# Padded row pitch for the high/low split operand buffers (z, h, y) in SBUF

A Trainium2 kernel in raw Bass, reviewed for correctness before it was run.

## The reference

~~~python
import jax, jax.numpy as jnp
from jax import lax
import numpy as np
D_MODEL = 1024
BATCH = 1
SEQ = 256
DEPTH = 2
GRID_W = 64
CTX_LEN = 256
EPS = 1e-6
D_FF = 2816
LRU_WIDTH = 512
LRU_HEADS = 8
LRU_HEAD_DIM = LRU_WIDTH // LRU_HEADS
CONV_WIDTH = 4
CONV_LEFT = 2
RG_C = 8.0
MLP_GROUPS = 4
MLP_GROUP_DIM = 128
MLP_WIDTH = MLP_GROUPS * MLP_GROUP_DIM
CHUNK = 128
ROWS_PER_CHUNK = CHUNK // GRID_W
MIX_WIDTH = LRU_WIDTH + MLP_WIDTH
IN_PROJ_WIDTH = 2 * LRU_WIDTH + 2 * MLP_WIDTH
N_MOD = 9
kernel_name = "hybrid_rglru_chunkmlp_macaron_dit"
def rmsnorm(x, g):
    x32 = x.astype(jnp.float32)
    y = x32 * lax.rsqrt(jnp.mean(x32 * x32, axis=-1, keepdims=True) + EPS)
    return (y * g.astype(jnp.float32)).astype(x.dtype)
def layernorm(x, g):
    x32 = x.astype(jnp.float32)
    mu = jnp.mean(x32, axis=-1, keepdims=True)
    xc = x32 - mu
    y = xc * lax.rsqrt(jnp.mean(xc * xc, axis=-1, keepdims=True) + EPS)
    return (y * g.astype(jnp.float32)).astype(x.dtype)
def modulate(z, shift, scale):
    return z * (1.0 + scale) + shift
def swiglu(z, w_in, w_out):
    gate, up = jnp.split(z @ w_in, 2, axis=-1)
    return (jax.nn.silu(gate) * up) @ w_out
def short_conv(x, w, b):
    n = x.shape[1]
    xp = jnp.pad(x, ((0, 0), (CONV_LEFT, CONV_WIDTH - 1 - CONV_LEFT), (0, 0)))
    y = b
    for k in range(CONV_WIDTH):
        y = y + xp[:, k:k + n] * w[k]
    return y
def rglru_coeffs(xc, w_r, b_r, w_i, b_i, lam):
    bsz, n, _ = xc.shape
    xh = xc.reshape(bsz, n, LRU_HEADS, LRU_HEAD_DIM)
    r = jax.nn.sigmoid(jnp.einsum("bnhd,hde->bnhe", xh, w_r).reshape(bsz, n, LRU_WIDTH) + b_r)
    i = jax.nn.sigmoid(jnp.einsum("bnhd,hde->bnhe", xh, w_i).reshape(bsz, n, LRU_WIDTH) + b_i)
    log_a = (-RG_C * r * jax.nn.softplus(-lam)).astype(jnp.float32)
    a = jnp.exp(log_a)
    b = jnp.sqrt(-jnp.expm1(2.0 * log_a)) * (i * xc).astype(jnp.float32)
    return a, b
def _combine(left, right):
    a_l, b_l = left
    a_r, b_r = right
    return a_l * a_r, a_r * b_l + b_r
def linear_scan(a, b, h0, reverse):
    a_cum, h = lax.associative_scan(_combine, (a, b), reverse=reverse, axis=1)
    return h + a_cum * h0[:, None, :]
def lru_scans(xl, conv_w, conv_b, w_r, b_r, w_i, b_i, lam, h0_f, h0_b):
    xc = short_conv(xl, conv_w, conv_b)
    a_f, b_f = rglru_coeffs(xc, w_r[0], b_r[0], w_i[0], b_i[0], lam[0])
    h_f = linear_scan(a_f, b_f, h0_f, reverse=False)
    a_b, b_b = rglru_coeffs(xc, w_r[1], b_r[1], w_i[1], b_i[1], lam[1])
    h_b = linear_scan(a_b, b_b, h0_b, reverse=True)
    return h_f, h_b
def spatial_gating(u, v, norm_g, w_s, b_s, n_chunks):
    bsz = v.shape[0]
    v = layernorm(v, norm_g)
    vc = v.reshape(bsz, n_chunks, CHUNK, MLP_GROUPS, MLP_GROUP_DIM)
    z = jnp.einsum("gpq,bnqgc->bnpgc", w_s, vc) + b_s.T[None, None, :, :, None]
    return u * z.reshape(u.shape)
def mix_out(p, h_f, h_b, sgu_norm_g, sgu_w, sgu_b, w_out, n_chunks):
    gl = p[..., LRU_WIDTH:2 * LRU_WIDTH]
    u = p[..., 2 * LRU_WIDTH:2 * LRU_WIDTH + MLP_WIDTH]
    v = p[..., 2 * LRU_WIDTH + MLP_WIDTH:]
    y_lru = (h_f + h_b).astype(p.dtype) * jax.nn.gelu(gl)
    y_sgu = spatial_gating(u, v, sgu_norm_g, sgu_w, sgu_b, n_chunks)
    return jnp.concatenate([y_lru, y_sgu], axis=-1) @ w_out
def setup_inputs(seed: int = 0) -> dict:
    key = jax.random.key(seed)
    ks = jax.random.split(key, 32)
    f32 = jnp.float32
    def nrm(k, shape, s):
        return jax.random.normal(k, shape, f32) * s
    def gain(k, shape):
        return 1.0 + 0.02 * jax.random.normal(k, shape, f32)
    u = jax.random.uniform(ks[20], (DEPTH, 2, LRU_WIDTH), f32, minval=0.9, maxval=0.999)
    a0 = u ** (1.0 / RG_C)
    lru_lambda = jnp.log(a0) - jnp.log1p(-a0)
    return {
        "x": nrm(ks[0], (BATCH, SEQ, D_MODEL), 1.0),
        "c": nrm(ks[1], (BATCH, D_MODEL), 1.0),
        "ctx": nrm(ks[2], (BATCH, CTX_LEN, D_MODEL), 1.0),
        "c_ctx": nrm(ks[3], (D_MODEL,), 1.0),
        "w_ada": nrm(ks[4], (DEPTH, D_MODEL, N_MOD * D_MODEL), 0.5 * D_MODEL ** -0.5),
        "b_ada": nrm(ks[5], (DEPTH, N_MOD * D_MODEL), 0.02),
        "ffn1_norm_g": gain(ks[6], (DEPTH, D_MODEL)),
        "ffn1_w_in": nrm(ks[7], (DEPTH, D_MODEL, 2 * D_FF), D_MODEL ** -0.5),
        "ffn1_w_out": nrm(ks[8], (DEPTH, D_FF, D_MODEL), D_FF ** -0.5),
        "mix_norm_g": gain(ks[9], (DEPTH, D_MODEL)),
        "w_in_mix": nrm(ks[10], (DEPTH, D_MODEL, IN_PROJ_WIDTH), D_MODEL ** -0.5),
        "lru_conv_w": nrm(ks[11], (DEPTH, CONV_WIDTH, LRU_WIDTH), CONV_WIDTH ** -0.5),
        "lru_conv_b": nrm(ks[12], (DEPTH, LRU_WIDTH), 0.02),
        "lru_w_r": nrm(ks[13], (DEPTH, 2, LRU_HEADS, LRU_HEAD_DIM, LRU_HEAD_DIM), LRU_HEAD_DIM ** -0.5),
        "lru_b_r": nrm(ks[14], (DEPTH, 2, LRU_WIDTH), 0.02),
        "lru_w_i": nrm(ks[15], (DEPTH, 2, LRU_HEADS, LRU_HEAD_DIM, LRU_HEAD_DIM), LRU_HEAD_DIM ** -0.5),
        "lru_b_i": nrm(ks[16], (DEPTH, 2, LRU_WIDTH), 0.02),
        "lru_lambda": lru_lambda,
        "sgu_norm_g": gain(ks[17], (DEPTH, MLP_WIDTH)),
        "sgu_w": nrm(ks[18], (DEPTH, MLP_GROUPS, CHUNK, CHUNK), CHUNK ** -0.5),
        "sgu_b": nrm(ks[19], (DEPTH, MLP_GROUPS, CHUNK), 0.02),
        "w_out_mix": nrm(ks[21], (DEPTH, MIX_WIDTH, D_MODEL), MIX_WIDTH ** -0.5),
        "ffn2_norm_g": gain(ks[22], (DEPTH, D_MODEL)),
        "ffn2_w_in": nrm(ks[23], (DEPTH, D_MODEL, 2 * D_FF), D_MODEL ** -0.5),
        "ffn2_w_out": nrm(ks[24], (DEPTH, D_FF, D_MODEL), D_FF ** -0.5),
        "final_norm_g": gain(ks[25], (D_MODEL,)),
    }
def reference(x, c, ctx, c_ctx, w_ada, b_ada, ffn1_norm_g, ffn1_w_in, ffn1_w_out,
              mix_norm_g, w_in_mix, lru_conv_w, lru_conv_b, lru_w_r, lru_b_r, lru_w_i,
              lru_b_i, lru_lambda, sgu_norm_g, sgu_w, sgu_b, w_out_mix,
              ffn2_norm_g, ffn2_w_in, ffn2_w_out, final_norm_g):
    bsz, n_lat, _ = x.shape
    rows = n_lat // GRID_W
    n_chunks_lat = rows // ROWS_PER_CHUNK
    n_chunks_ctx = CTX_LEN // CHUNK
    zeros_state = jnp.zeros((bsz, LRU_WIDTH), jnp.float32)
    sc = jax.nn.silu(c)
    scc = jax.nn.silu(c_ctx)[None, :]
    h, hc = x, ctx
    for l in range(DEPTH):
        last = l == DEPTH - 1
        m = jnp.split((sc @ w_ada[l] + b_ada[l])[:, None, :], N_MOD, axis=-1)
        mc = jnp.split((scc @ w_ada[l] + b_ada[l])[:, None, :], N_MOD, axis=-1)
        h = h + 0.5 * m[2] * swiglu(modulate(rmsnorm(h, ffn1_norm_g[l]), m[0], m[1]),
                                    ffn1_w_in[l], ffn1_w_out[l])
        hc = hc + 0.5 * mc[2] * swiglu(modulate(rmsnorm(hc, ffn1_norm_g[l]), mc[0], mc[1]),
                                       ffn1_w_in[l], ffn1_w_out[l])
        lru_p = (lru_conv_w[l], lru_conv_b[l], lru_w_r[l], lru_b_r[l],
                 lru_w_i[l], lru_b_i[l], lru_lambda[l])
        zc = modulate(rmsnorm(hc, mix_norm_g[l]), mc[3], mc[4])
        if not last:
            pc = zc @ w_in_mix[l]
            hf_c, hb_c = lru_scans(pc[..., :LRU_WIDTH], *lru_p, zeros_state, zeros_state)
            hc = hc + mc[5] * mix_out(pc, hf_c, hb_c, sgu_norm_g[l], sgu_w[l], sgu_b[l],
                                      w_out_mix[l], n_chunks_ctx)
        else:
            hf_c, hb_c = lru_scans(zc @ w_in_mix[l][:, :LRU_WIDTH], *lru_p,
                                   zeros_state, zeros_state)
        z = modulate(rmsnorm(h, mix_norm_g[l]), m[3], m[4])
        p = z @ w_in_mix[l]
        hf, hb = lru_scans(p[..., :LRU_WIDTH], *lru_p, hf_c[:, -1], hb_c[:, 0])
        h = h + m[5] * mix_out(p, hf, hb, sgu_norm_g[l], sgu_w[l], sgu_b[l],
                               w_out_mix[l], n_chunks_lat)
        h = h + 0.5 * m[8] * swiglu(modulate(rmsnorm(h, ffn2_norm_g[l]), m[6], m[7]),
                                    ffn2_w_in[l], ffn2_w_out[l])
        if not last:
            hc = hc + 0.5 * mc[8] * swiglu(modulate(rmsnorm(hc, ffn2_norm_g[l]), mc[6], mc[7]),
                                           ffn2_w_in[l], ffn2_w_out[l])
    return rmsnorm(h, final_norm_g)
_drawn_inputs = setup_inputs
def setup_inputs(seed=0):
    import zlib
    import numpy as np
    out = dict(_drawn_inputs(seed))
    spreads = {}
    factors = {'ffn1_norm_g': 8.0,
     'mix_norm_g': 3.915,
     'lru_b_r': 37.353,
     'lru_b_i': 32.555,
     'sgu_norm_g': 8.0,
     'sgu_b': 8.0,
     'ffn2_norm_g': 8.0,
     'final_norm_g': 7.949,
     'lru_conv_b': 3.174}
    for name, (base, spread) in spreads.items():
        noise = np.random.default_rng([zlib.crc32(name.encode()), seed]).standard_normal(out[name].shape)
        drawn = base * np.exp(spread * noise) if base else spread * noise
        out[name] = __import__('jax').numpy.asarray(drawn.astype(out[name].dtype))
    for name, factor in factors.items():
        out[name] = (out[name] * factor).astype(out[name].dtype)
    return out
~~~

## The kernel before

This version passed the check below.

Parts that the change does not touch are left out, as marked.

~~~python
from contextlib import ExitStack
import numpy as np
import concourse.bass as bass
from concourse import mybir
F32 = mybir.dt.float32
F32R = mybir.dt.float32r
ACT = mybir.ActivationFunctionType
ALU = mybir.AluOpType
AX_X = mybir.AxisListType.X
P = 128
D = 1024
KD = D // P
SEQ = 256
T = 512
DFF = 2816
KF = DFF // P
DEPTH = 2
LT = 4
NMOD = 9
EPS = 1e-6
RING = 4
SLOT = 8 * P
UP_SLOTS = 2 * KF
DOWN_SLOTS = 24
IN_SLOTS = 16
OUT_SLOTS = 8
LAYER_SLOTS = 2 * (UP_SLOTS + DOWN_SLOTS) + IN_SLOTS + OUT_SLOTS
SLOTS = DEPTH * LAYER_SLOTS
ADA_ORDER = [(0, 2), (0, 3), (0, 4), (0, 6), (0, 7), (0, 5), (0, 8), (1, 0), (1, 1), (1, 3),
             (1, 2), (1, 4), (1, 6), (1, 7), (1, 5), (1, 8)]
assert sorted(ADA_ORDER) == [(l, m) for l in range(DEPTH) for m in range(NMOD)][2:]
RING_MODS = {(0, 0): 5, (0, 1): 3, (1, 0): 3, (1, 1): 0}
Y_ORDER = (4, 0, 1, 5, 2, 3, 6, 7)
Y_POOL = 6
SIDE = 2
HEAD_SIDE = 4
MIX_HI_DVE = range(4, 16)
HALF = D // 2
ADA_RING = 2
C_CVEC = 0
C_BADA = C_CVEC + KD * 2
C_GAIN = C_BADA + DEPTH * NMOD * KD
C_CONV = C_GAIN + (DEPTH * 3 + 1) * KD
C_BR = C_CONV + DEPTH * 5 * LT
C_BI = C_BR + DEPTH * 2 * LT
C_LAM = C_BI + DEPTH * 2 * LT
C_SGU = C_LAM + DEPTH * 2 * LT
N_PAR = C_SGU + DEPTH * LT
def schedule():
    at, slot, mod, ring, ffn, tile = {}, 0, 0, 0, 0, 0
    for l in range(DEPTH):
        for i, part in enumerate(("ffn0", "mix", "ffn1")):
            n = 3 * l + i
            if n:
                at["norm", n] = dict(mod=mod)
                mod += 1
            if part == "mix":
                at[l, "in"] = dict(slot=slot)
                slot += IN_SLOTS
                at[l, "out"] = dict(slot=slot, tile=tile)
                slot += OUT_SLOTS
            else:
                f = int(part[3])
                mods = RING_MODS[l, f]
                at[l, "up", f] = dict(slot=slot, mod=mod, ring=ring, ffn=ffn, mods=mods)
                slot += UP_SLOTS
                mod += mods
                ring += mods
                at[l, "down", f] = dict(slot=slot, ffn=ffn, tile=tile)
                slot += DOWN_SLOTS
                ffn += 1
            tile += KD
    assert slot == SLOTS and mod == len(ADA_ORDER)
    return at
AT = schedule()
def build(nc, x_t, params, head_w, ada_w, weights, gate_w, sgu_w, sgu_b, out):
    with ExitStack() as ctx:
        def sb(name, shape, dt=F32, scope=ctx):
            return scope.enter_context(nc.sbuf_tensor(name, shape, dt))
        def sem(name):
            return ctx.enter_context(nc.semaphore(name))
        res = sb("res", [P, KD, T])
        with ExitStack() as ada_scope:
            ada_z = sb("ada_z", [P, KD, SLOT], F32, ada_scope)
        z_hi = sb("z_hi", [P, KD, T], F32R)
        z_lo = sb("z_lo", [P, KD, T], F32R)
        raw = sb("raw", [P, RING, SLOT])
        w_hi = sb("w_hi", [P, RING, SLOT], F32R)
        w_lo = sb("w_lo", [P, RING, SLOT], F32R)
        ada_raw = sb("ada_raw", [P, ADA_RING, HALF])
        ada_acc = sb("ada_acc", [P, 2, HALF])
        sel = sb("sel", [P, 2, 32])
        ada_turned = sb("ada_turned", [P, KD, 32])
        scr = sb("scr", [P, 3, T])
        mods = sb("mods", [P, DEPTH * NMOD * KD, 2])
        n_gain = sb("n_gain", [P, DEPTH * 3, KD, 2])
        n_shift = sb("n_shift", [P, DEPTH * 3, KD, 2])
        gates = sb("gates", [P, DEPTH * 3, KD, 2])
        par = sb("par", [P, N_PAR])
        c_cols = sb("c_cols", [P, KD, 32])
        ident = sb("ident", [P, P])
        ones = sb("ones", [P, P])
        lam_t = sb("lam_t", [P, 6, DEPTH * 2 * LT])
        half_b = sb("half_b", [P, 2, DEPTH * 2 * LT])
        tok = sb("tok", [P, 4])
        tokr = sb("tokr", [P, 4])
        mhalf = sb("mhalf", [P, 4])
        bn6 = sb("bn6", [P, 4, 6])
        bn2 = sb("bn2", [P, 4, 2])
        with ExitStack() as head_scope:
            ada_head = sb("ada_head", [P, KD, KD * 2 * P], F32, head_scope)
            head_sq = sb("head_sq", [P, KD, T], F32, head_scope)
        with ExitStack() as ffn_scope:
            h_hi = sb("h_hi", [P, KF, T], F32R, ffn_scope)
            h_lo = sb("h_lo", [P, KF, T], F32R, ffn_scope)
        with ExitStack() as y_scope:
            y_hi = sb("y_hi", [P, KD, T], F32R, y_scope)
            y_lo = sb("y_lo", [P, KD, T], F32R, y_scope)
        l_s = sb("l_s", [P, 4, T])
        l_q = sb("l_q", [P, 4, T])
        l_bx = sb("l_bx", [P, 4, T])
        l_a = sb("l_a", [P, 4, T])
        y_lru = sb("y_lru", [P, LT, T])
        gl = sb("gl", [P, LT, T])
        v_n = sb("v_n", [P, 4, 512])
        y_sgu = sb("y_sgu", [P, LT, T])
        xpad = sb("xpad", [P, 2, 2, SEQ + 3])
        xc = sb("xc", [P, LT, T])
        bd = sb("bd", [P, 16, P])
        ws = sb("ws", [P, LT, P])
        bs = sb("bs", [P, LT, P])
        bank = [ctx.enter_context(nc.psum_tensor(f"bank{i}", [P, 512], F32)) for i in range(8)]
        pa, po, p_ada, p_misc = bank[0:4], bank[4:6], bank[6], bank[7]
        x_bank = pa[0:2] + po
        raw_in = [sem(f"raw_in{i}") for i in range(RING)]
        ada_in = [sem(f"ada_in{i}") for i in range(ADA_RING)]
        hi_ready, lo_ready, slot_done = sem("hi_ready"), sem("lo_ready"), sem("slot_done")
        pre_in = [sem(f"pre_in{i}") for i in range(4)]
        acc_done, acc_read, pre_done = sem("acc_done"), sem("acc_read"), sem("pre_done")
        turned, mods_ready = sem("turned"), sem("mods_ready")
        head_in = [sem(f"head_in{i}") for i in range(KD)]
        head_sum, head_mm, head_turned = sem("head_sum"), sem("head_mm"), sem("head_turned")
        par_in, x_in, out_done, mix_in = sem("par_in"), sem("x_in"), sem("out_done"), sem("mix_in")
        const_ready, cvec_ready = sem("const_ready"), sem("cvec_ready")
        prepped, pool_chain, dve_chain, act_chain = sem("prepped"), sem("pool_chain"), sem("dve_chain"), sem("act_chain")
        silu_ready, hid_ready = sem("silu_ready"), sem("hid_ready")
        hid_hi_ready, hid_lo_ready = sem("hid_hi_ready"), sem("hid_lo_ready")
        res_ready, sq_ready, sqsum_ready = sem("res_ready"), sem("sq_ready"), sem("sqsum_ready")
        ss_done, var_ready, rstd_ready = sem("ss_done"), sem("var_ready"), sem("rstd_ready")
        diag_ready, bcast_done = sem("diag_ready"), sem("bcast_done")
        zt_ready, z_hi_ready, z_full_ready = sem("zt_ready"), sem("z_hi_ready"), sem("z_full_ready")
        z_ready = [sem("z_even_ready"), sem("z_odd_ready")]
        copy_ready, xc_ready, gate_mm = sem("copy_ready"), sem("xc_ready"), sem("gate_mm")
        ti_ready, exp_ready, bx_ready = sem("ti_ready"), sem("exp_ready"), sem("bx_ready")
        sqrt_ready, scan_ready = sem("sqrt_ready"), sem("scan_ready")
        gelu_ready, vvar_ready, vrstd_ready = sem("gelu_ready"), sem("vvar_ready"), sem("vrstd_ready")
        vn_ready, spatial_mm, zz_ready = sem("vn_ready"), sem("spatial_mm"), sem("zz_ready")
        y_ready, y_hi_ready = sem("y_ready"), sem("y_hi_ready")
        y_lo_dve, y_lo_pool = sem("y_lo_dve"), sem("y_lo_pool")
        lam_ready, bd_zero = sem("lam_ready"), sem("bd_zero")
        block = ctx.enter_context(nc.Block())
        HID0 = 2
        ACC0 = 1
        MODS0 = 1
        HID_LO0 = 1
        def dft(n):
            return SEQ if n >= 5 else T
        def streams(width):
            return 1 if width == SEQ else 2
        @block.sync
        def _(sp):
            def slot_dma(s, r):
                if isinstance(s, int) and s >= SLOTS:
                    return
                if not isinstance(s, int) or s >= RING:
                    sp.wait_ge(lo_ready, s - (RING - 1))
                src = weights[s] if isinstance(s, int) else weights[bass.ds(s, 1)].rearrange("a p n -> p (a n)")
                sp.dma_start(raw[:, r, :], src).then_inc(raw_in[r], 16)
            def piece(mod, p, r):
                u = mod * KD + 2 * (p % 4) + r
                c = slice((p // 4) * HALF, (p // 4 + 1) * HALF)
                src = ada_w[u, :, c] if isinstance(u, int) else ada_w[bass.ds(u, 1), :, c].rearrange("a p n -> p (a n)")
                sp.dma_start(ada_raw[:, r, :], src).then_inc(ada_in[r], 16)
            def piece_dma(at, i, p):
                if p < KD - 1:
                    mod = at["mod"] + i
                elif isinstance(i, int) and i == at["mods"] - 1:
                    nxt = [a for a in ring_stages if a["ring"] > at["ring"]]
                    if not nxt:
                        return
                    mod = nxt[0]["mod"]
                else:
                    mod = at["mod"] + i + 1
                for r in range(2):
                    sp.wait_ge(acc_done, ((at["ring"] + i) * KD + p) * 4 + 2 * r + 2)
                    piece(mod, (p + 1) % KD, r)
            def pre_dma(n, pairs):
                for i in pairs:
                    u = AT["norm", n]["mod"] * KD + 2 * i
                    sp.dma_start(ada_z[:, 2 * i:2 * i + 2, :],
                                 ada_w[u:u + 2].rearrange("a p n -> p a n")).then_inc(pre_in[i], 16)
            def stage(base):
                def body(i):
                    for q in range(4):
                        slot_dma(base + 8 + i * 4 + q, q)
                return body
            def ring_mod(at):
                def body(i):
                    for p in range(KD):
                        piece_dma(at, i, p)
                        slot_dma(at["slot"] + 12 + i * KD + p, p % RING)
                return body
            def run(body, n, peel):
                if n - peel > 0:
                    with sp.Fori(0, n - peel) as i:
                        body(i)
                for i in range(n - peel, n):
                    body(i)
            ring_stages = [AT[l, "up", f] for l in range(DEPTH) for f in range(2) if AT[l, "up", f]["mods"]]
            sp.dma_start(par[:], params).then_inc(par_in, 16)
            sp.dma_start(res[:], x_t).then_inc(x_in, 16)
            for k in range(KD):
                sp.dma_start(ada_head[:, k, :], head_w[k]).then_inc(head_in[k], 16)
                if k == 0:
                    for s in range(RING):
                        slot_dma(s, s)
            for s in range(RING, 8):
                slot_dma(s, s % RING)
            for r in range(ADA_RING):
                piece(0, 0, r)
            for l in range(DEPTH):
                for f in range(2):
                    up, down = AT[l, "up", f], AT[l, "down", f]
                    stage(up["slot"])(0)
                    if up["mods"]:
                        run(ring_mod(up), up["mods"], 1)
                    run(stage(up["slot"] + 4 + KD * up["mods"]), UP_SLOTS // 4 - 1 - 2 * up["mods"], 0)
                    final = l == DEPTH - 1 and f == 1
                    if final:
                        run(stage(down["slot"]), DOWN_SLOTS // 4, 2)
                        continue
                    body = stage(down["slot"])
                    for i in range(4):
                        body(i)
                        if i == 0:
                            sp.wait_ge(slot_done, down["slot"])
                        pre_dma(3 * l + 2 * f + 1, (i,))
                    with sp.Fori(4, DOWN_SLOTS // 4) as i:
                        body(i)
                    if f == 0:
                        sp.wait_ge(slot_done, down["slot"] + DOWN_SLOTS)
                        sp.wait_ge(bd_zero, l + 1)
                        for a in range(2):
                            sp.dma_start(bd[64 * a:64 * a + 64, :, 64 * a:64 * a + 64], gate_w[l, a]).then_inc(mix_in, 16)
                        sp.dma_start(ws[:], sgu_w[l]).then_inc(mix_in, 16)
                        sp.dma_start(bs[:], sgu_b[l].partition_broadcast(P)).then_inc(mix_in, 16)
                        body = stage(AT[l, "in"]["slot"])
                        run(body, IN_SLOTS // 4, 0)
                        sp.wait_ge(slot_done, AT[l, "out"]["slot"])
                        for i in range(2):
                            pre_dma(3 * l + 2, (2 * i, 2 * i + 1))
                            body(IN_SLOTS // 4 + i)
            for k in range(0, KD, 2):
                sp.wait_ge(zt_ready, 6 * KD + k + 2)
                sp.dma_start(out[:, k:k + 2, :], res[:, k:k + 2, 0:SEQ]).then_inc(out_done, 16)
            sp.wait_ge(out_done, 16 * KD // 2)
        @block.tensor
        def _(pe):
            def product(bank_ap, blk, r, rhs_hi, rhs_lo, start, stop):
                c = slice(blk * P, (blk + 1) * P)
                pe.matmul(bank_ap, w_hi[:, r, c], rhs_hi, start=start, stop=False)
                pe.matmul(bank_ap, w_hi[:, r, c], rhs_lo, start=False, stop=False)
                return pe.matmul(bank_ap, w_lo[:, r, c], rhs_hi, start=False, stop=stop)
            def ada_unit(dst, data, k):
                w = data.rearrange("p (b j i) -> p b j i", b=KD, j=4)
                for j in range(4):
                    m = pe.matmul(dst[32 * j:32 * j + 32, 0:256], c_cols[:, k, :], w[:, :, j, :],
                                  start=(k == 0), stop=(k == KD - 1), tile_position=(0, 32 * j))
                return m
            def ring_sum(at, i, h):
                if h == 0:
                    pe.wait_ge(mods_ready, MODS0 + at["mod"] + i)
                pe.wait_ge(acc_done, ((at["ring"] + i) * 2 + h + 1) * 16)
                w = ada_acc.rearrange("p s (b j i) -> p s b j i", b=4, j=4)
                for s in range(2):
                    for j in range(4):
                        m = pe.matmul(p_ada[32 * j:32 * j + 32, h * P:(h + 1) * P], sel[:, s, :], w[:, s, :, j, :],
                                      start=(s == 0), stop=(s == 1), tile_position=(0, 32 * j))
                m.then_inc(acc_read, 1)
            def gap_unit(n, k):
                if n == 3 * DEPTH:
                    return
                if k == 0:
                    pe.wait_ge(mods_ready, MODS0 + AT["norm", n]["mod"])
                if k % 2 == 0:
                    pe.wait_ge(pre_in[k // 2], 16 * n)
                m = ada_unit(p_ada, ada_z[:, k, :], k)
                if k == KD - 1:
                    m.then_inc(pre_done, 1)
            def norm(n):
                w = dft(n)
                if n == 0:
                    pe.wait_ge(const_ready, 1)
                if n == 0:
                    pe.wait_ge(head_sum, KD - 1)
                    for m in range(w // P):
                        mm = pe.matmul(po[0][:, m:m + 1], scr[:, 2, m * P:(m + 1) * P], ones[:, 0:1],
                                       start=(m == 0), stop=True, skip_group_check=True)
                else:
                    for k in range(0, 2):
                        gap_unit(n, k)
                    pe.wait_ge(sqsum_ready, 6 * n)
                    pe.wait_ge(res_ready, HID0 + KD * n)
                    for src in (2, 1):
                        if src == 1:
                            pe.wait_ge(sq_ready, KD * (n + 1))
                        for m in range(w // P):
                            mm = pe.matmul(po[0][:, m:m + 1], scr[:, src, m * P:(m + 1) * P], ones[:, 0:1],
# ... lines 319 to 336 left out
            def first_slots(n, base, banks):
# ... lines 338 to 340 left out
                for k in range(KD):
# ... lines 342 to 344 left out
                    for q, dst in enumerate(banks):
                        m = product(dst[:, 0:w], k, q, z_hi[:, k, 0:w], z_lo[:, k, 0:w], k == 0, k == KD - 1)
                        if k == KD - 1:
                            m.then_inc(slot_done, 1)
            def up_stage(l, f):
# ... lines 350 to 352 left out
                def slot(i, p):
                    q = p % 4
                    j2 = at["ffn"] * KF + i * 2 + p // 2
                    pe.wait_ge(lo_ready, at["slot"] + i * 4 + p + 1)
                    if q % 2 == 0:
                        pe.wait_ge(hid_ready, HID0 - 1 + j2)
                    for k in range(KD):
                        m = product(pa[q][:, 0:w], k, q, z_hi[:, k, 0:w], z_lo[:, k, 0:w], k == 0, k == KD - 1)
                    m.then_inc(slot_done, 1)
                side = HEAD_SIDE if n == 0 else SIDE
                pe.wait_ge(hid_ready, HID0 + at["ffn"] * KF)
                first_slots(n, at["slot"], pa[0:side])
                for p in range(side, 4):
# ... lines 366 to 376 left out
            def down_stage(l, f):
                at = AT[l, "down", f]
                w = dft(3 * l + 2 * f)
                with pe.Fori(0, 2) as i:
                    for dd in range(4):
                        for part, n_blk in enumerate((8, 8, 6)):
# ... lines 383 to 386 left out
                            for b in range(n_blk):
                                k = 8 * part + b
                                if dd == 0 and k in (0, KF - 2, KF - 1):
                                    pe.wait_ge(hid_lo_ready, HID_LO0 + at["ffn"] * KF + max(k + 1, KF - 2))
                                m = product(po[dd % 2][:, 0:w], b, q % RING, h_hi[:, k, 0:w], h_lo[:, k, 0:w],
                                            k == 0, k == KF - 1)
                            m.then_inc(slot_done, 1)
            def in_stage(l):
                at = AT[l, "in"]
                n = 3 * l + 1
                wl = SEQ if l == DEPTH - 1 else T
                pe.wait_ge(hid_ready, HID0 + KF * (2 * l + 1))
                first_slots(n, at["slot"], x_bank[0:SIDE])
                for q in range(SIDE, IN_SLOTS):
# ... lines 401 to 411 left out
                    if kind == 1:
                        for kk in range(2):
                            k = 2 * t + kk
                            c = slice(kk * 512, kk * 512 + 512)
                            for m_ in range(wl // P):
                                tk = slice(m_ * P, m_ * P + P)
                                pe.matmul(pa[m_][:], z_hi[:, k, tk], w_hi[:, q % 4, c], start=(k == 0), stop=False)
                                pe.matmul(pa[m_][:], z_lo[:, k, tk], w_hi[:, q % 4, c], start=False, stop=False)
                                m = pe.matmul(pa[m_][:], z_hi[:, k, tk], w_lo[:, q % 4, c], start=False, stop=(k == KD - 1))
                    else:
                        dst = {0: x_bank, 2: (po * 2), 3: pa}[kind][t]
                        for k in range(KD):
                            m = product(dst[:, 0:w], k, q % 4, z_hi[:, k, 0:w], z_lo[:, k, 0:w], k == 0, k == KD - 1)
                    m.then_inc(slot_done, 1)
                    if 4 <= q < 12:
# ... lines 427 to 448 left out
            def out_stage(l):
                at = AT[l, "out"]
                w = SEQ if l == DEPTH - 1 else T
                def slot(i, q):
                    pe.wait_ge(lo_ready, at["slot"] + 1 + i * 4 + q)
                    pe.wait_ge(res_ready, HID0 - 1 + at["tile"] + i * 4 + q)
                    for k in range(KD):
                        m = product(po[q % 2][:, 0:w], k, q, y_hi[:, k, 0:w], y_lo[:, k, 0:w], k == 0, k == KD - 1)
                    m.then_inc(slot_done, 1)
                pe.wait_ge(copy_ready, 8 * (l + 1))
                pe.wait_ge(lo_ready, at["slot"] + 2)
                pe.wait_ge(res_ready, HID0 + at["tile"])
                for n_, k in enumerate(Y_ORDER):
# ... lines 462 to 465 left out
                    for q in range(2):
                        m = product(po[q][:, 0:w], k, q, y_hi[:, k, 0:w], y_lo[:, k, 0:w], n_ == 0, n_ == KD - 1)
                        if n_ == KD - 1:
                            m.then_inc(slot_done, 1)
# ... lines 470 to 488 left out
        def _(act):
# ... lines 490 to 507 left out
            def norm(n):
# ... lines 509 to 511 left out
                for k in range(KD):
                    act.wait_ge(zt_ready, KD * n + k + 1)
                    for s in range(streams(w)):
                        c = slice(s * SEQ, (s + 1) * SEQ)
                        m = act.activation(z_hi[:, k, c], scr[:, k % 3, c], ACT.Identity, bias=n_shift[:, n, k, s:s + 1])
                    m.then_inc(z_hi_ready, 1)
                    if k % 2 and n:
# ... lines 519 to 524 left out
            def up_stage(l, f):
                at = AT[l, "up", f]
                w = dft(3 * l + 2 * f)
                with act.Fori(0, UP_SLOTS // 4) as i:
                    for q in range(4):
                        j = at["ffn"] * KF + i * 2 + q // 2
                        act.wait_ge(slot_done, at["slot"] + 1 + i * 4 + q)
                        if q % 2 == 0:
                            hi_in_loop(at["slot"], i, 4, q)
                            act.activation(scr[:, q // 2, 0:w], pa[q][:, 0:w], ACT.Silu).then_inc(silu_ready, 1)
                        else:
                            hi_in_loop(at["slot"], i, 4, q)
                            act.wait_ge(hid_ready, HID0 + 1 + j)
                            act.activation(h_hi[:, bass.ds(i * 2 + q // 2, 1), 0:w].rearrange("p a n -> p (a n)"),
                                           scr[:, 2, 0:w], ACT.Copy).then_inc(hid_hi_ready, 1)
            def down_stage(l, f):
# ... lines 541 to 546 left out
            def in_stage(l):
# ... lines 548 to 592 left out
                for n_, k in enumerate(Y_ORDER):
                    act.wait_ge(y_ready, 8 * l + n_ + 1)
                    src = y_lru if k < 4 else y_sgu
                    act.activation(y_hi[:, k, 0:wl], src[:, k % 4, 0:wl], ACT.Copy).then_inc(y_hi_ready, 1)
            def out_stage(l):
                at = AT[l, "out"]
# ... lines 599 to 625 left out
        def _(dve):
# ... lines 627 to 653 left out
            def norm(n):
# ... lines 655 to 692 left out
                def z_low(k):
                    dve.wait_ge(z_hi_ready, KD * n + k + 1)
                    for s in range(streams(w)):
                        c = slice(s * SEQ, (s + 1) * SEQ)
                        m = dve.scalar_tensor_tensor(z_lo[:, k, c], scr[:, k % 3, c], n_shift[:, n, k, s:s + 1],
                                                     z_hi[:, k, c].bitcast(F32), ALU.add, ALU.subtract)
                    m.then_inc(z_ready[k % 2], 1)
                def head_turn(b):
# ... lines 701 to 731 left out
            def up_stage(l, f):
                at = AT[l, "up", f]
                w = dft(3 * l + 2 * f)
                def slot(i, p):
# ... lines 736 to 738 left out
                    if q % 2 == 1:
                        jj = i * 2 + p // 2
                        j = at["ffn"] * KF + jj
                        dve.wait_ge(silu_ready, j + 1)
                        dve.wait_ge(hid_lo_ready, HID_LO0 + j)
                        dve.tensor_tensor(scr[:, 2, 0:w], scr[:, q // 2, 0:w], pa[q][:, 0:w], ALU.mult).then_inc(hid_ready, 1)
                    split_lo(s + 4, q)
                    if q % 2 == 1:
                        dve.wait_ge(hid_hi_ready, j + 1)
                        hid = slice(jj, jj + 1) if isinstance(jj, int) else bass.ds(jj, 1)
                        dve.tensor_tensor(h_lo[:, hid, 0:w].rearrange("p a n -> p (a n)"), scr[:, 2, 0:w],
                                          h_hi[:, hid, 0:w].rearrange("p a n -> p (a n)").bitcast(F32),
                                          ALU.subtract).then_inc(hid_lo_ready, 1)
                def ring_pieces(i, p):
# ... lines 753 to 820 left out
            def in_stage(l):
# ... lines 822 to 868 left out
                for n_ in range(Y_POOL, KD):
                    k = Y_ORDER[n_]
                    src = y_lru if k < 4 else y_sgu
                    dve.wait_ge(y_hi_ready, 8 * l + n_ + 1)
                    dve.tensor_tensor(y_lo[:, k, 0:wl], src[:, k % 4, 0:wl], y_hi[:, k, 0:wl].bitcast(F32),
                                      ALU.subtract).then_inc(y_lo_dve, 1)
            def out_stage(l):
# ... lines 876 to 919 left out
        def _(pool):
# ... lines 921 to 947 left out
            def norm(n):
# ... lines 949 to 961 left out
                for k in range(1, KD, 2):
                    pool.wait_ge(z_full_ready, KD // 2 * (n - 1) + k // 2 + 1)
                    pool.tensor_tensor(z_lo[:, k, 0:w], scr[:, k % 3, 0:w], z_hi[:, k, 0:w].bitcast(F32),
                                       ALU.subtract).then_inc(z_ready[1], 1)
            def in_stage(l):
# ... lines 967 to 978 left out
                for n_ in range(Y_POOL):
                    k = Y_ORDER[n_]
                    pool.wait_ge(y_hi_ready, 8 * l + n_ + 1)
                    src = y_lru if k < 4 else y_sgu
                    pool.tensor_tensor(y_lo[:, k, 0:wl], src[:, k % 4, 0:wl], y_hi[:, k, 0:wl].bitcast(F32),
                                       ALU.subtract).then_inc(y_lo_pool, 1)
            def zero_blocks(l):
# ... lines 986 to 1011 left out
def _weight_stream(w_in, w_out, w_in_mix, w_out_mix):
# ... lines 1013 to 1016 left out
    for f in range(2):
        up = w_in[f].reshape(KD, P, 2, KF, P).transpose(3, 2, 1, 0, 4).reshape(UP_SLOTS, P, SLOT)
        down = np.zeros((KD, P, 24, P), w_out[f].dtype)
        down[:, :, :KF] = w_out[f].reshape(KF, P, KD, P).transpose(2, 1, 0, 3)
        down = down.reshape(KD, P, 3, SLOT).transpose(0, 2, 1, 3).reshape(DOWN_SLOTS, P, SLOT)
        parts += [up, down]
# ... lines 1023 to 1031 left out
def kernel(**inputs):
# ... lines 1033 to 1056 left out
    args = [nc.dram_tensor(k, v.shape, F32, kind="ExternalInput").ap() for k, v in arrays.items()]
    out = nc.dram_tensor("out", (P, KD, SEQ), F32, kind="ExternalOutput").ap()
# ... lines 1059 to 1062 left out
~~~

## The change

The change gives the rows of `z_hi`, `h_hi`, `h_lo`, `y_hi` and `y_lo` a few spare columns, so that consecutive rows no longer lie exactly 2 KiB apart. The pads `Z_PAD`, `HI_PAD` and `LO_PAD` are sized to fit the SBUF left over beside the largest phase, the FFN. Every access still names columns inside `0:w` of a row, so the arithmetic, the matmul operands and the semaphore protocol are meant to stay as they were.

~~~diff
--- before.py
+++ after.py
@@ -36,8 +36,11 @@
 HEAD_SIDE = 4
 MIX_HI_DVE = range(4, 16)
 HALF = D // 2
 ADA_RING = 2
+Z_PAD = 4
+HI_PAD = 16
+LO_PAD = 8
 C_CVEC = 0
 C_BADA = C_CVEC + KD * 2
 C_GAIN = C_BADA + DEPTH * NMOD * KD
 C_CONV = C_GAIN + (DEPTH * 3 + 1) * KD
@@ -81,9 +84,9 @@
             return ctx.enter_context(nc.semaphore(name))
         res = sb("res", [P, KD, T])
         with ExitStack() as ada_scope:
             ada_z = sb("ada_z", [P, KD, SLOT], F32, ada_scope)
-        z_hi = sb("z_hi", [P, KD, T], F32R)
+        z_hi = sb("z_hi", [P, KD, T + Z_PAD], F32R)
         z_lo = sb("z_lo", [P, KD, T], F32R)
         raw = sb("raw", [P, RING, SLOT])
         w_hi = sb("w_hi", [P, RING, SLOT], F32R)
         w_lo = sb("w_lo", [P, RING, SLOT], F32R)
@@ -110,13 +113,13 @@
         with ExitStack() as head_scope:
             ada_head = sb("ada_head", [P, KD, KD * 2 * P], F32, head_scope)
             head_sq = sb("head_sq", [P, KD, T], F32, head_scope)
         with ExitStack() as ffn_scope:
-            h_hi = sb("h_hi", [P, KF, T], F32R, ffn_scope)
-            h_lo = sb("h_lo", [P, KF, T], F32R, ffn_scope)
+            h_hi = sb("h_hi", [P, KF, T + HI_PAD], F32R, ffn_scope)
+            h_lo = sb("h_lo", [P, KF, T + LO_PAD], F32R, ffn_scope)
         with ExitStack() as y_scope:
-            y_hi = sb("y_hi", [P, KD, T], F32R, y_scope)
-            y_lo = sb("y_lo", [P, KD, T], F32R, y_scope)
+            y_hi = sb("y_hi", [P, KD, T + HI_PAD], F32R, y_scope)
+            y_lo = sb("y_lo", [P, KD, T + LO_PAD], F32R, y_scope)
         l_s = sb("l_s", [P, 4, T])
         l_q = sb("l_q", [P, 4, T])
         l_bx = sb("l_bx", [P, 4, T])
         l_a = sb("l_a", [P, 4, T])
~~~

## The check

The check is the build for the chip, then a run in the instruction-level simulator with its race detector on. The run must end, and the outputs must be finite and agree with the reference within bounds. The ways it can end:

A. it passes
B. a data race: two accesses to the same memory (SBUF, PSUM or DRAM) that nothing orders, a PSUM bank conflict among them
C. a semaphore race: a wait that different increments can meet, or an increment or clear that is not ordered with a wait and can change what the wait sees
D. deadlock or hang: instructions wait on each other for ever, whether the build finds the cycle, the simulator stops, or the run times out
E. NaN or inf turns up in an output or on the way
F. wrong values: finite, but they differ from the reference by more than the check allows
G. a read of memory that was never written or still holds another tile's data, or an access out of bounds
H. the build refuses the kernel: no space, an operand or instruction that the hardware rules do not allow, or a check of the builder such as low-precision accumulation
I. the chip stops the program with an error

## The review, before the run

No instruction, wait or increment changes. What moves is addresses, and this kernel overlays buffers by closing `ada_scope`, `head_scope`, `ffn_scope` and `y_scope` early. The overlays therefore carry the risk. Offsets below are bytes per partition.

**Capacity.** Everything before the overlay adds up to about 120,200 bytes, plus 128 for `Z_PAD`. The FFN pair is now 22·528·4 + 22·520·4 = 92,224. The total is near 212,600, against about 212,800. It is tight but fits.

**Operand shapes.** `h_hi[:, bass.ds(...), 0:w].rearrange("p a n -> p (a n)")` merges a dimension of size 1. The old version already did this with `w = 256` on a 512 pitch, so a row longer than the slice builds. Pads are never read by the visible slices. Starts remain aligned to 4 bytes.

**`ada_z` over `z_hi`/`z_lo`.** `z_hi` is now 16,512 bytes, so its row 7 reaches 112 bytes into `ada_z[:, 4]`, and `z_lo` is shifted by 128. The refill DMAs wait for every z reader (`sp.wait_ge(slot_done, down["slot"])`, and the out-slot wait in the mixer). The opposite direction, z writes after the gap units, rests on partly hidden code. It is safe if all units precede the broadcast.

**Head over h.** `n_shift` and `n_gain` of norm 0 need the finished head modulation, so `ada_head` is consumed before any h write. Safe.

**h over the mixer.** The `bd`, `ws` and `bs` loads wait for `down["slot"] + DOWN_SLOTS`. The in-stage results follow later slots. Safe.

**y over the scan buffers.** Previously `y_hi` + `y_lo` = 32,768 bytes, exactly `l_s` + `l_q` + `l_bx` + `l_a`. Now `y_hi` takes 8·528·4 = 16,896 and `y_lo` takes 8·520·4 = 16,640, together 33,536. The pair runs 768 bytes past `l_a`, into `y_lru`, which is allocated next at offset 32,768.

Row 7 of `y_lo` starts at 16,896 + 7·2,080 = 31,456. In layer 0 `wl` is 512, so the write ends at 33,504. Columns 328 to 511 of `y_lo[:, 7]` are the same bytes as `y_lru[:, 0, 0:184]`. In layer 1 `wl` is 256 and the write ends at 32,480, so only layer 0 overlaps.

`y_lru[:, 0]` is a live source in this very phase:
- With `Y_ORDER = (4, 0, 1, 5, 2, 3, 6, 7)` and `Y_POOL = 6`, GpSimd reads it at `n_ = 1` in `pool.tensor_tensor(y_lo[:, k, 0:wl], src[:, k % 4, 0:wl], ...)`, and posts only `y_lo_pool`.
- VectorE writes `y_lo[:, 7]` at `n_ = 7` after `dve.wait_ge(y_hi_ready, 8 * l + n_ + 1)`.

That wait proves that ScalarE finished all eight `y_hi` copies, ScalarE's own read of `y_lru[:, 0]` included. It does not prove that GpSimd has finished its own read. ScalarE's loop waits only on `y_ready`, and the visible VectorE loop does not wait on `y_lo_pool`. The TensorE out stage, which must consume the low halves, comes too late to order this. No chain runs from the GpSimd read to the VectorE write.

In time the read will probably come first, so values may well be right. The race detector, though, should see an unordered read and write of the same SBUF bytes.

**Further row shifts.** In layer 0 `y_hi[:, 1]` now touches the first 64 bytes of `l_s[:, 2]`, and `y_hi[:, 4]` the first 256 bytes of `l_q[:, 1]`. `y_lo[:, 4]` spans rows 0 and 1 of `l_a`. If the scans are released row by row, these are further conflicts. The hidden in-stage code decides.

**Semaphores and numerics.** Counts are untouched, so there is no new deadlock or semaphore race. Rounding is unchanged.

Least trusted place: the tail of `y_lo`, row 7, lying over `y_lru` row 0 in layer 0. Spare space after `l_a` or a VectorE wait on `y_lo_pool` would remove this conflict, with the row shifts checked as well.

Chances: A 12%, B 77%, C 1%, D 1%, E 1%, F 3%, G 1%, H 4%, I 0%.
Forecast: B

## The result

The version failed with a data race.

~~~text
RaceCondition: Single-core race (core 0)
WRITE(y_lo) without proper synchronization with prior op READ(y_lru) which is Pool instruction #58, but this WRITE is only synchronized with Pool instructions through #56.
Prior Instruction I-10337 :  PL TensorTensor wait:S[y_hi_ready]>=2 out=[dt.float32r@y_lo_set:[[4160, 128], [1, 512]]] in=[dt.float32@y_lru_set:[[2048, 128], [1, 512]], dt.float32@y_hi_set:[[4224, 128], [1, 512]]] op=AluOpType.subtract  update:S[y_lo_pool]++1
Current Instruction I-8491 : DVE TensorTensor wait:S[y_hi_ready]>=8 out=[dt.float32r@y_lo_set+3640:[[4160, 128], [1, 512]]] in=[dt.float32@y_sgu_set+1536:[[2048, 128], [1, 512]], dt.float32@y_hi_set+3696:[[4224, 128], [1, 512]]] op=AluOpType.subtract  update:S[y_lo_dve]++1
~~~

## The repair

A later version passed the same check. Against the failing version:

~~~diff
--- before.py
+++ after.py
@@ -111,20 +111,20 @@
         bn6 = sb("bn6", [P, 4, 6])
         bn2 = sb("bn2", [P, 4, 2])
         with ExitStack() as head_scope:
             ada_head = sb("ada_head", [P, KD, KD * 2 * P], F32, head_scope)
             head_sq = sb("head_sq", [P, KD, T], F32, head_scope)
         with ExitStack() as ffn_scope:
             h_hi = sb("h_hi", [P, KF, T + HI_PAD], F32R, ffn_scope)
             h_lo = sb("h_lo", [P, KF, T + LO_PAD], F32R, ffn_scope)
         with ExitStack() as y_scope:
-            y_hi = sb("y_hi", [P, KD, T + HI_PAD], F32R, y_scope)
-            y_lo = sb("y_lo", [P, KD, T + LO_PAD], F32R, y_scope)
+            y_hi = sb("y_hi", [P, KD, T], F32R, y_scope)
+            y_lo = sb("y_lo", [P, KD, T], F32R, y_scope)
         l_s = sb("l_s", [P, 4, T])
         l_q = sb("l_q", [P, 4, T])
         l_bx = sb("l_bx", [P, 4, T])
         l_a = sb("l_a", [P, 4, T])
         y_lru = sb("y_lru", [P, LT, T])
         gl = sb("gl", [P, LT, T])
         v_n = sb("v_n", [P, 4, 512])
         y_sgu = sb("y_sgu", [P, LT, T])
         xpad = sb("xpad", [P, 2, 2, SEQ + 3])
~~~

## Why

**The fault.** `y_scope` is closed right after `y_hi` and `y_lo`, so the tensors declared next (`l_s`, `l_q`, `l_bx`, `l_a`, then `y_lru`) reuse the same space. In bytes per partition, counted from the start of that space, the old pair filled 2 · 8 · 512 · 4 = 32,768. The four scan buffers fill 4 · 4 · 512 · 4 = 32,768 as well, so `y_lo` ended exactly where `y_lru` begins.

The change breaks that equality:

- `y_hi = sb("y_hi", [P, KD, T + HI_PAD], F32R, y_scope)` takes 8 · 528 · 4 = 16,896.
- `y_lo = sb("y_lo", [P, KD, T + LO_PAD], F32R, y_scope)` takes 8 · 520 · 4 = 16,640.

The pair is 33,536 long. Row 7 of `y_lo` starts at 16,896 + 7 · 2,080 = 31,456 and, with 512 columns, ends at 33,504. Its last 736 bytes, columns 328 to 511, are the bytes of `y_lru[:, 0, 0:184]`.

**How the message arises.** The prior instruction reads `y_lru_set` from its start and waits for `S[y_hi_ready]>=2`. In `8 * l + n_ + 1` that is `l = 0`, `n_ = 1`, where `Y_ORDER[1]` is 0. It is GpSimd's low half of `y_lru` row 0.

The current instruction writes `y_lo_set+3640`, and 3640 = 7 · 520, so row 7. It reads `y_sgu_set+1536`, which is row 3, and waits for `S[y_hi_ready]>=8`: `l = 0`, `n_ = 7`.

`y_hi_ready` is raised by ScalarE's copies. Eight of them prove that ScalarE has read `y_lru` row 0, not that GpSimd has. GpSimd posts `y_lo_pool` for its read, and the VectorE loop does not wait on it. The tool says the same: the read is Pool instruction #58, and the write is ordered only through #56. The write without that wait was harmless before, because row 7 did not reach `y_lru`.

**The repair.** Both `y_hi` and `y_lo` go back to `[P, KD, T]`. The pair is again 32,768 bytes and ends where `y_lru` starts, so the conflicting access no longer exists. This is a cure, not a silenced check. It also puts the y rows back in line with the rows of the scan buffers.

Both lines are needed. With only `y_lo` restored, row 7 would end at 16,896 + 7 · 2,048 + 2,048 = 33,280. With only `y_hi` restored, it would end at 16,384 + 7 · 2,080 + 2,048 = 32,992. Either still enters `y_lru` (by arithmetic; not run).

`Z_PAD` and the pads on `h_hi` and `h_lo` remain in the version that passed, so they are not the cause. A VectorE wait on `y_lo_pool`, or spare space after `l_a`, would remove this one conflict with the pads kept (not run).

**Not settled.** The padded y rows also shifted across rows of `l_s`, `l_q`, `l_bx` and `l_a`. The run reports one race, so whether accesses that come after it raced too is unknown. Nor does it show whether the values came out wrong.

## On a chip

It could do harm on a chip: nothing orders this GpSimd read against the VectorE write, and the Trainium skill's architecture overview calls unsynchronised concurrent access to the same memory a real hazard. If the VectorE write landed first, GpSimd would subtract `y_hi` from a small residual instead of `y_lru`, so in `y_lo[:, 0]`, columns 0 to 183, the low half would nearly cancel the high half. By the code the write comes six `y_hi_ready` counts after the read is released, so the read would probably win, but no chip run is shown.

## The review in hindsight

The review was right, and named the exact pair the tool reported. The deciding step was comparing the size of the overlaid pair with the buffers beneath it: "The pair runs 768 bytes past `l_a`, into `y_lru`". It then went down to the row that crosses, row 7 of `y_lo` in layer 0, and looked for another engine still reading those bytes.

It also separated what `y_hi_ready` proves (ScalarE is done) from what it does not (GpSimd is done). The tool's "only synchronized with Pool instructions through #56" confirms that. The run reported none of the scan-buffer shifts it listed as a second suspicion.

## What to carry to other kernels

When a buffer that shares space with others is padded, add up the sizes on both sides of the overlay again: an exact fit leaves no room, and the excess lands in whatever is allocated next. For each row that crosses, list every engine still using the bytes beneath it. A wait on one engine's semaphore does not by itself show that another reader of the same source has finished. Unchanged waits are no proof of safety when addresses move.
